# A change to a kernel

A Trainium2 kernel in raw Bass for eight cores. Each change is traced through the code before it is run; then its result is given, and at the end why.

## The inputs

From the reference program:

~~~python
D_MODEL = 1024
BATCH = 1
SEQ = 16384
DEPTH = 1
HEAD_DIM = 64
NSA_HEADS = 8
NSA_GROUPS = 2
NSA_REP = NSA_HEADS // NSA_GROUPS
CMP_BLOCK = 32
CMP_STRIDE = 16
CMP_HIDDEN = 256
SEL_BLOCK = 64
SEL_TOPK = 16
NSA_WINDOW = 512
NSA_QBLOCK = 128
SWA_HEADS = 8
SWA_KV_HEADS = 2
SWA_REP = SWA_HEADS // SWA_KV_HEADS
SWA_WINDOW = 128
SWA_QBLOCK = 128
D_FF = 4 * D_MODEL
NUM_BUCKETS = 32
MAX_DISTANCE = 1024
N_BIAS_HEADS = NSA_HEADS + SWA_HEADS
RMS_EPS = 1e-6
NSA_Q_DIM = NSA_HEADS * HEAD_DIM
NSA_KV_DIM = NSA_GROUPS * HEAD_DIM
SWA_Q_DIM = SWA_HEADS * HEAD_DIM
SWA_KV_DIM = SWA_KV_HEADS * HEAD_DIM
IN_SIZES = (NSA_Q_DIM,) + (NSA_KV_DIM,) * 6 + (3 * NSA_HEADS, SWA_Q_DIM, SWA_KV_DIM, SWA_KV_DIM, D_MODEL, D_MODEL)
IN_DIM = int(sum(IN_SIZES))
IN_OFFSETS = tuple(int(o) for o in np.cumsum(IN_SIZES)[:-1])
def setup_inputs(seed: int = 0) -> dict:
    key = jax.random.key(seed)
    ks = jax.random.split(key, 20)
    nrm = lambda k, shape, scale: jax.random.normal(k, shape, jnp.float32) * scale
    gain = lambda k: 1.0 + nrm(k, (DEPTH, D_MODEL), 0.05)
    cin = CMP_BLOCK * HEAD_DIM
    return {
        'x': nrm(ks[0], (BATCH, SEQ, D_MODEL), 1.0),
        'norm_mix_pre': gain(ks[1]),
        'norm_mix_post': gain(ks[2]),
        'norm_mlp_pre': gain(ks[3]),
        'norm_mlp_post': gain(ks[4]),
        'w_in': nrm(ks[5], (DEPTH, D_MODEL, IN_DIM), D_MODEL ** -0.5),
        'cmp_pos_k': nrm(ks[6], (DEPTH, CMP_BLOCK, HEAD_DIM), 0.5),
        'cmp_w1_k': nrm(ks[7], (DEPTH, cin, CMP_HIDDEN), cin ** -0.5),
        'cmp_w2_k': nrm(ks[8], (DEPTH, CMP_HIDDEN, HEAD_DIM), CMP_HIDDEN ** -0.5),
        'cmp_pos_v': nrm(ks[9], (DEPTH, CMP_BLOCK, HEAD_DIM), 0.5),
        'cmp_w1_v': nrm(ks[10], (DEPTH, cin, CMP_HIDDEN), cin ** -0.5),
        'cmp_w2_v': nrm(ks[11], (DEPTH, CMP_HIDDEN, HEAD_DIM), CMP_HIDDEN ** -0.5),
        'attn_sinks': nrm(ks[12], (DEPTH, SWA_HEADS), 0.5),
        'rel_bias': nrm(ks[13], (NUM_BUCKETS, N_BIAS_HEADS), 0.5),
        'w_up_nsa': nrm(ks[14], (DEPTH, NSA_Q_DIM, D_MODEL), NSA_Q_DIM ** -0.5),
        'w_up_swa': nrm(ks[15], (DEPTH, SWA_Q_DIM, D_MODEL), SWA_Q_DIM ** -0.5),
        'w_out': nrm(ks[16], (DEPTH, D_MODEL, D_MODEL), D_MODEL ** -0.5),
        'w_mlp_in': nrm(ks[17], (DEPTH, D_MODEL, D_FF), D_MODEL ** -0.5),
        'w_mlp_out': nrm(ks[18], (DEPTH, D_FF, D_MODEL), D_FF ** -0.5),
    }
~~~

## The kernel

This version passes the check below. Parts that the changes do not touch are left out, as marked.

~~~python
import contextlib
import numpy as np
import ml_dtypes
import concourse.bass as bass
import concourse.mybir as mybir
from concourse.bass_utils import run_bass_kernel_spmd
F32 = mybir.dt.float32
BF16 = mybir.dt.bfloat16
ALU = mybir.AluOpType
AF = mybir.ActivationFunctionType
NCORES = 8
S = 16384
D = 1024
NCH = S // 128
NOWN = 16
# ... lines 16 to 35 left out
class Pass:
    def __init__(self, idx, kind, j, g, n, p0):
        self.idx, self.kind, self.j, self.g, self.n, self.p0 = idx, kind, j, g, n, p0
        self.npair = (n + 1) // 2
        self.last = p0 + self.npair - 1
        self.then = [[] for _ in range(self.npair)]
    def width(self, pi):
        return min(2, self.n - 2 * pi)
class Work:
    def __init__(self, kind, ps=None, j=None, g=None, half=None):
        self.kind, self.ps, self.j, self.g, self.half = kind, ps, j, g, half
        self.no = None
class AttnPlan:
    def __init__(self):
        self.passes, self.pairs, self.by = [], [], {}
# ... lines 51 to 53 left out
        last = self.by["sel", NOWN - 1, 1]
        self.put(last, last.npair - 1, Work("norm", last), Work("fcopy", j=NOWN - 1),
# ... lines 56 to 58 left out
        for ps in self.passes:
            assert ps.idx < NOT or ps.idx - NOT in self.norm_of
            for w in [w for ws in ps.then for w in ws]:
# ... lines 62 to 67 left out
                elif w.kind in ("band", "trb"):
# ... lines 69 to 73 left out
                elif w.kind == "fcopy":
                    self.fcopy_after[w.j] = nn
    def run(self, kind, j, g, n):
        ps = Pass(len(self.passes), kind, j, g, n, len(self.pairs))
        self.passes.append(ps)
        self.by[kind, j, g] = ps
        self.pairs += [(ps, pi) for pi in range(ps.npair)]
        return ps
    def put(self, ps, pi, *work):
        ps.then[min(pi, ps.npair - 1)] += work
    def block(self, j):
        k, put = j + 1, self.put
        if k < NOWN:
            c, w, s = [], [], []
            for g in range(2):
                c.append(self.run("cmp", k, g, self.ch[k].nct))
                w.append(self.run("win", k, g, 5))
                s.append(self.run("swa", k, g, 2))
            put(w[0], 0, Work("band", c[0], half=0))
            if j >= 1:
                put(w[0], 1, Work("norm", self.by["sel", j - 1, 1]))
# ... lines 95 to 97 left out
            if j == 0:
                put(w[0], 1, Work("pick", self.by["cmp", 0, 0]))
                put(s[0], 0, Work("pick", self.by["cmp", 0, 1]))
# ... lines 101 to 112 left out
        S = [self.run("sel", j, g, self.ch[j].nkt) for g in range(2)]
        if k == NOWN:
            put(S[0], 1, Work("norm", self.by["sel", j - 1, 1]))
# ... lines 116 to 133 left out
def build():
    nc = bass.Bass("TRN2", target_bir_lowering=False)
    PE, DVE, ACT, POOL, SP = nc.tensor, nc.vector, nc.scalar, nc.gpsimd, nc.sync
    def inp(name, shape, dt=F32):
        return nc.dram_tensor(name, list(shape), dt, kind="ExternalInput")
# ... lines 139 to 180 left out
    kw_d = scratch("kw_d", [64, 16, 2, 640])
    vw_d = scratch("vw_d", [128, 16, 5, 2, 65])
    k2_d = scratch("k2_d", [64, 16, 2, 256])
# ... lines 184 to 189 left out
    def sem(name):
        return root.enter_context(nc.semaphore(name))
# ... lines 192 to 195 left out
        def ps(name, shape=(128, 512), dt=F32):
# ... lines 197 to 199 left out
    with root:
# ... lines 201 to 203 left out
        epst = sb("epst", [128, 1], F32)
        KT = sb("KT", [128, 2, S], BF16)
        KTf = KT[:].rearrange("p g s -> p (g s)")
        KC = sb("KC", [128, 2, 1024], BF16)
        uE0 = KC[:].rearrange("p g (a n) -> p (g a) n", n=EB)
        Wg = KTf[:, 0:S].rearrange("p (k a n) -> p k a n", k=8, a=2)
        Wu = KTf[:, S:S + S // 2].rearrange("p (a k n) -> p a k n", a=2, k=4)
        Wo = KTf[:, S + S // 2:2 * S].rearrange("p (k n) -> p k n", k=8)
        wg_cast, wuo_cast, w1_cast, w2_cast = sem("wg_cast"), sem("wuo_cast"), sem("w1_cast"), sem("w2_cast")
        wg_in, tab_cast, uE0_in = sem("wg_in"), sem("tab_cast"), sem("uE0_in")
        stage_end = sem("stage_end")
        n_stage = [0]
        def end_stage():
            n_stage[0] += 1
            for eng in (PE, DVE, ACT, POOL, SP):
                eng.drain().then_inc(stage_end, 1)
            for eng in (PE, DVE, ACT, POOL, SP):
                eng.wait_ge(stage_end, 5 * n_stage[0])
        init_done = sem("init_done")
        gn_in = sem("gn_in")
        esP = contextlib.ExitStack()
        sbP, psP = maker(esP)
        VAf = sbP("VAf", [128, NCH * 130 + 64], BF16)
        VA = VAf[:, 0:NCH * 130].rearrange("p (t g e) -> p t g e", g=2, e=65)
        GS = sbP("GS", [128, 16, 24], F32)
        VCf = sbP("VCf", [128, 8 * 130 + 64], BF16)
        VC = VCf[:, 0:8 * 130].rearrange("p (t g e) -> p t g e", g=2, e=65)
        band = sbP("band", [128, 8, 256], BF16)
        ident = sbP("ident", [128, 128], BF16)
        cmpm = sbP("cmpm", [128, 2, 128], BF16)
        cval = sbP("cval", [128, 1], F32)
        indic_in, const_in = sem("indic_in"), sem("const_in")
        uTw, WKw = sbP("uTw", [128, 8192], BF16), sbP("WKw", [128, 3072], BF16)
        BS = uTw[:].rearrange("p (i g c) -> p i g c", i=8, g=2)
        BA = WKw[:, 0:2048].rearrange("p (i g c) -> p i g c", i=2, g=2)
# ... lines 239 to 244 stand in the diff
        q_mm, q_copied = sem("c_q_mm"), [sem("c_q_act"), sem("c_q_dve")]
        wq_in = [sem("wq0_in"), sem("wq1_in")]
        xq = [sbQ(f"xq{i}", [128, 8, 512], F32) for i in range(2)]
        uq = [x[:].rearrange("p k n -> p (k n)").bitcast(BF16).rearrange("p (k n) -> p k n", k=8) for x in xq]
        uq_in = [sem("uq0_in"), sem("uq1_in")]
        QT = [(4 * half + hp, ob) for half in range(2) for ob in range(4) for hp in range(4)]
        NQA = 4
        qst = [uTw[:, 512 * n:512 * n + 512] for n in range(8)]
        def query(n, p_q):
            hp, ob = QT[n]
            for kc in range(8):
                mm = PE.matmul(p_q[:], WQ[hp // 4][:, kc, 128 * (hp % 4):128 * (hp % 4) + 128], uq[ob // 2][:, kc, 512 * (ob % 2):512 * (ob % 2) + 512],
                               start=(kc == 0), stop=(kc == 7))
            mm.then_inc(q_mm, 1)
        def stage_a():
            es = contextlib.ExitStack()
            sbA, psA = maker(es)
            WK = WKw[:].rearrange("p (k n) -> p k n", k=8)
            WV, WW = (sbA(n, [128, 8, w], BF16) for n, w in (("WV", 408), ("WW", 256)))
            hvs = sbA("hvs", [128, 16, 5], F32)
            xt = xq
            sq = WQ[1]
            uT = [uTw[:, 4096 * i:4096 * i + 4096].rearrange("p (k n) -> p k n", k=8) for i in range(2)]
            rs = [sbA(f"rs{i}", [128, 512], F32) for i in range(2)]
            stg = [t.rearrange("p (r n) -> p r n", r=16) for t in
                   (KC[:].rearrange("p g n -> p (g n)"), band[:].rearrange("p i n -> p (i n)"), QA00[:].rearrange("p s n -> p (s n)")[:, 0:2048])]
            kst = [sbA(f"kst{i}", [128, 640], BF16) for i in range(2)]
            k2st = [sbA(f"k2st{i}", [128, 256], BF16) for i in range(2)]
            vst = [sbA(f"vst{i}", [128, 5, 2, 65], BF16) for i in range(2)]
            v2st = [sbA(f"v2st{i}", [128, 2, 2, 65], BF16) for i in range(2)]
            p_st, p_kcn, p_vcn, p_ks, p_w, p_v0 = (psA(n) for n in ("p_st", "p_kcn", "p_vcn", "p_ks", "p_w", "p_v0"))
            p_v1 = psA("p_v1", [128, 2, 512])
            p_qa = [p_st, p_ks, p_vcn, p_kcn]
            NB = 32
# ... lines 279 to 324 left out
            def sp():
# ... lines 326 to 332 left out
                def store(tb):
# ... lines 334 to 339 left out
                    if tb % 2 == 1:
# ... lines 341 to 347 left out
                        for g in range(2):
                            SP.dma_start(out=kw_d.ap()[:, j, g, :], in_=kst[b][64 * g:64 * g + 64, :]).then_inc(own_out[b], 16)
                            SP.dma_start(out=k2_d.ap()[:, j, g, :], in_=k2st[b][64 * g:64 * g + 64, :]).then_inc(own_out[b], 16)
# ... lines 351 to 533 left out
                    mm.then_inc(v_mm, 1)
                PE.wait_ge(ln_done, NB)
                PE.wait_ge(stg_done, 2 * NB)
                PE.wait_ge(ks_copied, 2 * NB)
                PE.wait_ge(k2_copied, NB // 2)
                PE.wait_ge(wq_in[0], 16)
                PE.wait_ge(uq_in[0], 16)
                for n in range(NQA):
                    query(n, p_qa[n])
            with es:
                pool()
                sp()
                act()
                dve()
                pe()
                end_stage()
        def stage_c():
            es = contextlib.ExitStack()
            sbC, psC = maker(es)
            X2 = [sbC("X2a", [128, 8, 1024], BF16)[:], uq[0], uq[1]]
            X2.append(X2[0])
            W1 = [w[:].rearrange("p k (a n) -> p (k a) n", a=2) for w in WQ]
            W2 = [sbC(f"W2_{i}", [128, 2, 64], BF16) for i in range(2)]
            posc = [sbC(f"posc{i}", [128, 16], BF16) for i in range(2)]
            cb = [sbC(f"cb{i}", [128, 2], F32) for i in range(2)]
            G = [[sbC(f"G{m}{i}", [128, 512], BF16) for i in range(2)] for m in range(2)]
            p_h = [psC(f"p_h{i}") for i in range(3)]
            p_q = [psC(f"p_q{i}") for i in range(2)] + p_h[1:3]
            p_c, p_o, p_vo = psC("p_c", [128, 2]), psC("p_o"), psC("p_vo", [128, 4, 64])
            qst_out = [sem(f"qst{i}_out") for i in range(8)]
            gates_rooted = sem("c_gs")
            w_in = [sem("c_w0_in"), sem("c_w1_in")]
            x2_in, c_zero = [sem(f"x2_{i}_in") for i in range(4)], sem("c_zero")
            c_done, cb_done, h_done, g_done = sem("c_pos"), sem("c_cb"), sem("c_h"), sem("c_gelu")
            o_done, kc_copied, vc_copied = sem("c_o"), sem("c_kc_copied"), sem("c_vc_copied")
            KV = [(kv, g) for kv in range(2) for g in range(2)]
            def pool():
                POOL.memset(KC[0:64, :, 1023:1024], 0.0).then_inc(c_zero, 1)
                for i in range(2):
                    POOL.memset(G[1][i][:, 511:512], 0.0).then_inc(c_zero, 1)
                x2_load(0)
                POOL.wait_ge(q_mm, 16)
                w_load(0)
                POOL.wait_ge(q_mm, 24)
                x2_load(1)
                POOL.wait_ge(q_mm, 32)
                w_load(1)
                x2_load(2)
                POOL.wait_ge(h_done, 4)
                x2_load(3)
                POOL.wait_ge(c_zero, 3)
            def w_load(i):
                POOL.dma_start(out=W1[i], in_=w1c[i].ap().rearrange("(jp p) n -> p jp n", p=128)).then_inc(w_in[i], 16)
                POOL.dma_start(out=W2[i][:], in_=w2c[i].ap().rearrange("(hc p) d -> p hc d", p=128)).then_inc(w_in[i], 16)
                POOL.dma_start(out=posc[i][:], in_=posc_in[i].ap()).then_inc(w_in[i], 16)
            def sp():
                for n in range(32):
                    SP.wait_ge(q_copied[n % 2], n // 2 + 1)
                    q_store(n)
                for i in range(8):
                    SP.wait_ge(qst_out[i], 64)
                SP.wait_ge(tab_cast, 96)
                SP.dma_start(out=BW, in_=ntw_d.ap()).then_inc(tab_in, 16)
                SP.dma_start(out=BS, in_=nts_d.ap()).then_inc(tab_in, 16)
                SP.dma_start(out=BA, in_=nta_d.ap()).then_inc(ba_in, 16)
                SP.dma_start(out=band[:], in_=band_in.ap()).then_inc(band_sem, 16)
                SP.dma_start(out=QA00[0:64, 0, :].rearrange("p (r q) -> p r q", r=4),
                             in_=qn_d.ap().rearrange("(r d) t -> d r t", d=64)[:, 0:4, 0:128]).then_inc(qa00_in, 16)
            def q_store(n):
                hp, ob = QT[n]
                dst = (qn_d if hp < 4 else qs_d).ap()[128 * (hp % 4):128 * (hp % 4) + 128, 512 * ob:512 * ob + 512]
                SP.dma_start(out=dst, in_=qst[n % 8]).then_inc(qst_out[n % 8], 16)
            def x2_load(i):
                kv, g = KV[i]
                src = (kcnT, vcnT)[kv].ap()[64 * g:64 * g + 64].rearrange("p (ul b) n -> p b ul n", b=2)
                for b in range(2):
                    POOL.dma_start(out=X2[i][64 * b:64 * b + 64], in_=src[:, b]).then_inc(x2_in[i], 16)
            def act():
                ACT.preload_act_table_set("sigmoid_and_others")
                ACT.activation(GS[:], GS[:], AF.Sigmoid).then_inc(gates_rooted, 1)
                for n in range(NQA, 32, 2):
                    ACT.wait_ge(q_mm, n + 1)
                    if n >= 8:
                        ACT.wait_ge(qst_out[n % 8], 16 * (n // 8))
                    ACT.activation(qst[n % 8], p_q[n % 4][:], AF.Copy, scale=SCALE).then_inc(q_copied[0], 1)
                ACT.preload_act_table_set("gelu_apprx_tanh_and_others")
                ACT.wait_ge(c_zero, 3)
                for i, (kv, g) in enumerate(KV):
                    for nb in range(2):
                        n = 512 - nb
                        m = 2 * i + nb
                        for hc in range(2):
                            q = 2 * m + hc
                            ACT.wait_ge(h_done, q + 1)
                            ACT.wait_ge(cb_done, kv + 1)
                            if m >= 2:
                                ACT.wait_ge(o_done, m - 1)
                            ACT.activation(G[nb][hc][:, 0:n], p_h[q % 3][:, 0:n], AF.Gelu_apprx_tanh,
# ... lines 632 to 637 stand in the diff
                        DVE.wait_ge(qst_out[n % 8], 16 * (n // 8))
                    DVE.tensor_scalar(qst[n % 8], p_q[n % 4][:], SCALE, None, ALU.mult).then_inc(q_copied[1], 1)
                for i, (kv, g) in enumerate(KV):
                    if g == 0:
                        DVE.wait_ge(c_done, kv + 1)
                        DVE.tensor_copy(cb[kv][:], p_c[:]).then_inc(cb_done, 1)
                    for nb in range(2):
                        n0, n = nb * 512, 512 - nb
                        m = 2 * i + nb
                        DVE.wait_ge(o_done, m + 1)
                        if kv == 0:
                            DVE.tensor_copy(KC[0:64, g, n0:n0 + n], p_o[0:64, 0:n]).then_inc(kc_copied, 1)
                        else:
                            if nb == 0:
                                DVE.tensor_scalar(VC[:, 0, g, 0:64], p_vo[:, 0, :], cval[:, 0:1], None, ALU.mult)
                                DVE.tensor_copy(VC[:, 0, g, 64:65], cval[:])
                            t0 = 1 - nb
                            DVE.tensor_copy(VC[:, nb * 4 + t0:(nb + 1) * 4, g, 0:64], p_vo[:, t0:4]).then_inc(vc_copied, 1)
            def pe():
                for n in range(NQA, 32):
                    hp, ob = QT[n]
                    if n == 8:
                        PE.wait_ge(uq_in[1], 16)
                    if n == 16:
                        PE.wait_ge(wq_in[1], 16)
                    if n >= 8:
                        PE.wait_ge(q_copied[n % 2], n // 2 - 1)
                    query(n, p_q[n % 4])
                def hidden(i, nb):
                    kv = KV[i][0]
                    n0, n = nb * 512, 512 - nb
                    for hc in range(2):
                        q = 4 * i + 2 * nb + hc
                        if q >= 3:
                            PE.wait_ge(g_done, q - 2)
                        elif q:
# ... lines 674 to 689 left out
                            mm = PE.matmul(p_o[0:64, 0:n], W2[0][:, hc, :], G[nb][hc][:, 0:n], start=(hc == 0), stop=(hc == 1))
                    else:
                        if m > 4:
                            PE.wait_ge(vc_copied, m - 4)
                        for t4 in range(4):
                            for hc in range(2):
                                mm = PE.matmul(p_vo[:, t4, :], G[nb][hc][:, t4 * 128:(t4 + 1) * 128], W2[1][:, hc, :],
                                               start=(hc == 0), stop=(hc == 1))
                    mm.then_inc(o_done, 1)
                before = None
                for i, (kv, g) in enumerate(KV):
                    if g == 0:
                        PE.wait_ge(w_in[kv], 48)
                        if kv:
                            PE.wait_ge(cb_done, kv)
                        for hc in range(2):
                            for jp in range(16):
                                mm = PE.matmul(p_c[:, hc:hc + 1], W1[kv][:, jp, hc * 128:(hc + 1) * 128],
                                               posc[kv][:, jp:jp + 1], start=(jp == 0), stop=(jp == 15))
                        mm.then_inc(c_done, 1)
                    PE.wait_ge(x2_in[i], 32)
                    for nb in range(2):
                        hidden(i, nb)
                        if before:
                            second(*before)
                        before = (i, nb)
                second(*before)
            with es:
                pool()
                sp()
                act()
                dve()
                pe()
                end_stage()
        def stage_d():
# ... lines 725 to 734 stand in the diff
            PT = [sbD(f"PT{i}", [128, 1024], BF16) for i in range(3)]
            PC = sbD("PC", [128, 8, 512], BF16)
            score = [sbD(f"score{g}", [128, 310], F32) for g in range(2)]
            work, work2 = (sbD(n, [128, 310], F32) for n in ("work", "work2"))
            top, thr = sbD("top", [128, 16], F32), sbD("thr", [128, 1], F32)
            rs4, fac, rs4s = (sbD(n, [128, 4], F32) for n in ("rs4", "fac", "rs4s"))
            ntmp = work2[:, 0:256].rearrange("p (h d) -> p h d", h=4)
            Mtok = [sbD(f"Mtok{g}", [128, 5, 128], BF16) for g in range(2)]
            OT = [sbD(f"OT{i}", [128, 512], BF16) for i in range(NOT)]
            oacc = [[sbD(f"o{n}{p}", [128, 2, 4, 64], F32) for n in "ab"] for p in range(2)]
            oab = [sbD(f"oab{i}", [128, 512], BF16) for i in range(2)]
            oTs = [sbD(f"oTs{i}", [128, 4, 128], BF16) for i in range(2)]
            psS = [psD(f"psS{i}", [128, 2, 512]) for i in range(2)]
            psO = [psD(f"psO{i}") for i in range(2)]
            psN, psM = psD("psN"), psD("psM")
            trv = psN[:].bitcast(BF16)[:, 0:264].rearrange("p (h e) -> p h e", h=4)
            trf = psN[:].bitcast(BF16).rearrange("p (m c) -> p m c", m=8)
            trb = psM[:].bitcast(BF16).rearrange("p (m c) -> p m c", m=8)
            plan = AttnPlan()
            ch = plan.ch
            sink_in, b31_in_qa, d_zero = sem("d_sink_in"), sem("b31_in_qa"), sem("d_zero")
            esink_done = sem("esink_done")
            win_in, swa_in, at_in = ([sem(f"{n}{p}_in") for p in range(2)] for n in ("win", "swa", "at"))
            qa_in = [[qa00_in if p == g == 0 else sem(f"qa{p}{g}_in") for g in range(2)] for p in range(2)]
            s_done, exp_done, o_done = sem("scores_done"), sem("exp_done"), sem("o_done")
            evacuated = sem("psO_evacuated")
            n_full, n_free = sem("psN_full"), sem("psN_free")
            m_full, m_free = sem("psM_full"), sem("psM_free")
            step, mtok_done, fcopied = sem("dve_step"), sem("mtok_done"), sem("oacc_copied")
            o_out = [sem("oa_out"), sem("ob_out")]
            def qa_loads(j):
                return 16 * sum(ch[i].nseg for i in range(j % 2, j + 1, 2))
            def row(w, r):
                return w.ap()[r * 128:(r + 1) * 128, :]
            casts = [(wg_d.ap()[:, kc, a, :], row(w_g[a], kc), wg_cast) for kc in range(8) for a in range(2)]
            casts += [(wuo_d.ap()[:, r, :], row((w_upA, w_upB)[r // 4] if r < 8 else w_out, r % 4 if r < 8 else r - 8), wuo_cast)
                      for r in range(16)]
            casts += [(w1_d.ap()[:, kc, 1024 * q:1024 * q + 1024], row(w_m1, kc)[:, 1024 * q:1024 * q + 1024], w1_cast)
# ... lines 773 to 779 stand in the diff
                    POOL.memset(V2j[p][:, 260:324], 0.0).then_inc(d_zero, 1)
                for g in range(2):
                    POOL.memset(score[g][:], 0.0).then_inc(d_zero, 1)
                for g in range(2):
                    POOL.memset(Mtok[g][:], 0.0).then_inc(d_zero, 1)
                for p in range(2):
                    for g in range(2):
                        POOL.dma_start(out=QA[p][g][126:127, :, :], in_=b31_in.ap()[:, g]).then_inc(b31_in_qa, 16)
                for ps in plan.passes:
                    if ps.idx < len(casts):
                        POOL.wait_ge(o_done, ps.last + 1)
                        dst, src, cast_done = casts[ps.idx]
                        POOL.dma_start(out=dst, in_=src).then_inc(cast_done, 16)
            def sp():
                def qa_load(j, g):
                    for slot in range(ch[j].nseg):
                        SP.dma_start(out=QA[j % 2][g][0:64, slot, :].rearrange("p (r q) -> p r q", r=4),
                                     in_=qn_d.ap().rearrange("(r d) t -> d r t", d=64)[:, 4 * g:4 * g + 4, 128 * j:128 * j + 128]).then_inc(qa_in[j % 2][g], 16)
                def vw_load(j):
# ... lines 799 to 806 stand in the diff
                    SP.dma_start(out=atj[j % 2][:], in_=atab_in.ap()[:, j, :]).then_inc(at_in[j % 2], 16)
                def misc_load(j):
                    if j >= 2:
                        SP.wait_ge(mtok_done, 2 * (j - 2) + 2)
                        SP.wait_ge(o_done, plan.by["swa", j - 2, 1].last + 1)
                    kw_load(SP, j)
                    vw_load(j)
                    swa_load(j)
                    at_load(j)
                vw_load(0)
                qa_load(0, 1)
                swa_load(0)
                SP.dma_start(out=esink[:], in_=sinks_in.ap()).then_inc(sink_in, 16)
                at_load(0)
                qa_load(1, 0)
                qa_load(1, 1)
                misc_load(1)
                for ps in plan.passes:
                    if ps.kind == "sel" and ps.g == 0 and ps.j + 2 < NOWN:
                        misc_load(ps.j + 2)
                    for w in [w for ws in ps.then for w in ws]:
                        if w.kind == "fin":
                            SP.wait_ge(n_free, w.no + 1)
                            SP.dma_start(out=o_d[w.half].ap()[:, :, w.j * 128:(w.j + 1) * 128], in_=oTs[w.half][:]).then_inc(o_out[w.half], 16)
                    if ps.kind == "sel" and ps.j + 2 < NOWN:
                        SP.wait_ge(s_done, ps.last + 1)
                        qa_load(ps.j + 2, ps.g)
                    if ps is plan.by["sel", NOWN - 1, 0]:
                        SP.wait_ge(wg_cast, 16 * 16)
                        SP.wait_ge(s_done, ps.last + 1)
                        SP.dma_start(out=KTf[:, 0:S], in_=wg_d.ap().rearrange("p k a n -> p (k a n)")).then_inc(wg_in, 16)
                        SP.dma_start(out=uE0, in_=uo_d.ap()[:, :, 0:EB]).then_inc(uE0_in, 16)
                for ab in range(2):
                    SP.wait_ge(o_out[ab], 16 * NOWN)
                SP.wait_ge(wg_in, 16)
                SP.wait_ge(uE0_in, 16)
            def probs(ps, pi):
                if ps.kind == "cmp":
                    return PC[:, 2 * pi:2 * pi + ps.width(pi), :].rearrange("p t c -> p (t c)")
                return PT[(ps.p0 + pi) % 3][:, 0:512 * ps.width(pi)]
            def act():
                kw_load(ACT, 0)
                ACT.preload_act_table_set("exp_and_others")
                for ps, pi in plan.pairs:
                    q = ps.p0 + pi
                    ACT.wait_ge(s_done, q + 1)
                    if ps.kind == "cmp" and pi == 0 and ps.j + ps.g:
                        ACT.wait_ge(m_full, plan.band_of[ps.j - 1 + ps.g, 1 - ps.g, 1] + 1)
                    if q >= 3:
                        ACT.wait_ge(o_done, q - 2)
                    ACT.activation(probs(ps, pi), psS[q % 2][:, 0:ps.width(pi), :].rearrange("p a c -> p (a c)"),
                                   AF.Exp).then_inc(exp_done, 1)
                    if q == plan.by["win", 0, 0].last:
                        ACT.wait_ge(sink_in, 16)
                        ACT.activation(esink[:], esink[:], AF.Exp).then_inc(esink_done, 1)
            def pe():
# ... lines 863 to 868 stand in the diff
                            PE.wait_ge(b31_in_qa, 64)
                        elif ps.kind == "swa":
                            PE.wait_ge(swa_in[p], 48 * (j // 2 + 1))
                            PE.wait_ge(ba_in, 16)
                        else:
                            PE.wait_ge(qa_in[p][g], qa_loads(j))
                            if ps.kind == "win" and ps.j == ps.g == 0:
                                PE.wait_ge(tab_in, 32)
                            if ps.kind == "win":
                                PE.wait_ge(win_in[p], 32 * (j // 2 + 1))
                    if q >= 2:
                        PE.wait_ge(exp_done, q - 1)
                    for h2 in range(ps.width(pi)):
                        i = 2 * pi + h2
                        biased, ks = False, slice(i * 128, (i + 1) * 128)
                        if ps.kind == "sel":
                            k = 127 if i < ch[j].near0 else 126
                            lhsT, rhs = KT[0:k, g, ks], QA[p][g][0:k, 2 * i // 62, :]
# ... lines 887 to 901 stand in the diff
                        if biased:
                            mm = PE.matmul(psS[q % 2][:, h2, :], ident[:], bias, start=False, stop=True)
                    mm.then_inc(s_done, 1)
                def values(ps, pi):
                    q = ps.p0 + pi
                    p, g = ps.j % 2, ps.g
                    w = ps.width(pi)
                    if pi == 0 and ps.idx >= 2:
                        PE.wait_ge(evacuated, ps.idx - 1)
                    if pi == 0 and ps.kind == "win" and ps.j == ps.g == 0:
                        PE.wait_ge(d_zero, 4)
                    PE.wait_ge(exp_done, q + 1)
                    pr = probs(ps, pi)
                    for h2 in range(w):
                        i = 2 * pi + h2
                        e = (i * 2 + g) * 65
                        v = {"sel": VAf, "cmp": VCf, "win": VWj[p], "swa": V2j[p]}[ps.kind][:, e:e + 128]
                        mm = PE.matmul(psO[ps.idx % 2][:], v, pr[:, h2 * 512:(h2 + 1) * 512], start=(i == 0), stop=(i == ps.n - 1))
                    mm.then_inc(o_done, 1)
                PE.wait_ge(const_in, 48)
                PE.wait_ge(band_sem, 16)
                scores(0)
                scores(1)
                for ps, pi in plan.pairs:
                    if ps.p0 + pi + 2 < len(plan.pairs):
                        scores(ps.p0 + pi + 2)
                    values(ps, pi)
                    for w in ps.then[pi]:
                        if w.kind == "norm":
                            PE.wait_ge(evacuated, w.ps.idx + 1)
                            if w.no:
                                PE.wait_ge(n_free, w.no)
                            for h in range(4):
                                mm = PE.transpose(trv[:, h, 0:65], OT[w.ps.idx % NOT][0:65, h * 128:(h + 1) * 128], ident[0:65, 0:65])
                            mm.then_inc(n_full, 1)
                        elif w.kind == "band":
                            if w.no:
                                PE.wait_ge(m_free, w.no)
                            ns = ch[w.ps.j].nsel
                            for i in range(w.ps.n):
                                for a in range(2):
                                    h = 2 * w.half + a
                                    mm = PE.matmul(psM[:, 256 * a:256 * a + ns], PC[:, i, h * 128:(h + 1) * 128], band[:, i, 0:ns],
                                                   start=(i == 0 and a == 0), stop=(i == w.ps.n - 1 and a == 1))
                            mm.then_inc(m_full, 1)
                        elif w.kind == "trb":
                            PE.wait_ge(mtok_done, 2 * w.j + w.g + 1)
                            PE.wait_ge(m_free, w.no)
                            for s in range(ch[w.j].nseg):
                                mm = PE.transpose(trb[:, s, :], Mtok[w.g][:, s, :], ident[:])
                            mm.then_inc(m_full, 1)
                        elif w.kind == "fin":
                            PE.wait_ge(fcopied, 2 * w.j + w.half + 1)
                            PE.wait_ge(n_free, w.no)
                            for c4 in range(4):
# ... lines 957 to 962 stand in the diff
                    steps[0] += 1
                    DVE.wait_ge(step, steps[0])
                def normalize(ps, no):
                    kind = {"cmp": 0, "sel": 1, "win": 2, "swa": 3}[ps.kind]
                    DVE.wait_ge(n_full, no + 1)
                    if kind == 3:
                        DVE.wait_ge(esink_done, 1)
                        chained(DVE.tensor_tensor(rs4[:], trv[:, :, 64], esink[:, 4 * ps.g:4 * ps.g + 4], ALU.add))
                    else:
                        chained(DVE.tensor_scalar(rs4[:], trv[:, :, 64], 1e-30, None, ALU.max))
                    chained(DVE.reciprocal(fac[:], rs4[:]))
                    if kind != 3:
                        gv = GS[:, ps.j, :].rearrange("p (g r b) -> p g r b", g=2, r=4)[:, ps.g, :, kind]
                        chained(DVE.tensor_tensor(fac[:], fac[:], gv, ALU.mult))
                    acc = oacc[ps.j % 2][1 if kind == 3 else 0][:, ps.g]
                    fb = fac[:].unsqueeze(2).broadcast_to([128, 4, 64])
                    if kind in (0, 3):
                        if ps.j >= 2:
                            DVE.wait_ge(fcopied, 2 * (ps.j - 2) + 2)
                        DVE.tensor_tensor(acc, trv[:, :, 0:64], fb, ALU.mult).then_inc(n_free, 1)
                        DVE.wait_ge(n_free, no + 1)
                    else:
                        DVE.tensor_tensor(ntmp, trv[:, :, 0:64], fb, ALU.mult).then_inc(n_free, 1)
                        DVE.wait_ge(n_free, no + 1)
                        chained(DVE.tensor_tensor(acc, acc, ntmp, ALU.add))
                def block_scores(ps, half, no):
                    sc = score[ps.g][:, 0:ch[ps.j].nsel]
                    r2 = rs4s[:, 2 * half:2 * half + 2]
                    DVE.wait_ge(m_full, no + 1)
                    chained(DVE.tensor_scalar(r2, psM[:].rearrange("p (a c) -> p a c", a=2)[:, :, 0], 1e-30, None, ALU.max))
                    chained(DVE.reciprocal(r2, r2))
                    p0, p1 = (psM[:, 256 * a:256 * a + ch[ps.j].nsel] for a in range(2))
                    if half == 0:
                        if ps.j == ps.g == 0:
                            DVE.wait_ge(d_zero, 6)
                        chained(DVE.tensor_scalar(sc, p0, rs4s[:, 0:1], None, ALU.mult))
                    else:
                        chained(DVE.scalar_tensor_tensor(sc, p0, rs4s[:, 2:3], sc, ALU.mult, ALU.add))
                    DVE.scalar_tensor_tensor(sc, p1, rs4s[:, 2 * half + 1:2 * half + 2], sc, ALU.mult, ALU.add).then_inc(m_free, 1)
                    DVE.wait_ge(m_free, no + 1)
                def pick(j, g):
                    n = 62 * ch[j].nseg
                    DVE.wait_ge(at_in[j % 2], 16 * (j // 2 + 1))
                    chained(DVE.tensor_tensor(work[:, 0:n], score[g][:, 0:n], atj[j % 2][:, 0:n], ALU.add))
                    chained(DVE.max(top[:, 0:8], work[:, 0:n]))
                    chained(DVE.match_replace(work2[:, 0:n], top[:, 0:8], work[:, 0:n], -1e9))
                    chained(DVE.max(top[:, 8:16], work2[:, 0:n]))
                    chained(DVE.tensor_scalar(thr[:], top[:, 15:16], -4096.0, None, ALU.max))
                    if j:
                        DVE.wait_ge(m_full, plan.trb_of[j - 1, g] + 1)
                    else:
                        DVE.wait_ge(d_zero, 8)
                    DVE.tensor_scalar(Mtok[g][:, 0:ch[j].nseg, 64:126], work[:, 0:n].rearrange("p (m c) -> p m c", c=62),
                                      thr[:, 0:1], NEG, ALU.is_lt, ALU.mult).then_inc(mtok_done, 1)
                    DVE.wait_ge(mtok_done, 2 * j + g + 1)
                for ps, pi in plan.pairs:
                    if pi == ps.npair - 1:
                        DVE.wait_ge(o_done, ps.last + 1)
                        if ps.idx >= NOT:
                            DVE.wait_ge(n_full, plan.norm_of[ps.idx - NOT] + 1)
                        DVE.tensor_copy(OT[ps.idx % NOT][0:65, :], psO[ps.idx % 2][0:65, :]).then_inc(evacuated, 1)
                    for w in ps.then[pi]:
                        if w.kind == "norm":
                            normalize(w.ps, w.no)
                        elif w.kind == "band":
                            block_scores(w.ps, w.half, w.no)
                        elif w.kind == "pick":
# ... lines 1030 to 1035 stand in the diff
                            DVE.tensor_copy(QA[w.j % 2][w.g][64:126, 0:ns, :].rearrange("p s (h q) -> p s h q", h=4),
                                            trb[64:126, 0:ns, :].unsqueeze(2).broadcast_to([62, ns, 4, 128])).then_inc(m_free, 1)
                            DVE.wait_ge(m_free, w.no + 1)
                        elif w.kind == "fcopy":
                            DVE.wait_ge(n_free, plan.fcopy_after[w.j])
                            for ab in range(2):
                                if w.j:
                                    DVE.wait_ge(n_full, plan.fin_of[w.j - 1, ab] + 1)
                                DVE.tensor_copy(oab[ab][:], oacc[w.j % 2][ab][:].rearrange("p g h d -> p (g h d)")).then_inc(fcopied, 1)
                            DVE.wait_ge(fcopied, 2 * w.j + 2)
                        elif w.kind == "fin":
                            DVE.wait_ge(n_full, w.no + 1)
                            if w.j:
                                DVE.wait_ge(o_out[w.half], 16 * w.j)
                            DVE.tensor_copy(oTs[w.half][:], trf[:, 0:4, :]).then_inc(n_free, 1)
            with es:
                pool()
                sp()
                act()
                dve()
                pe()
                end_stage()
        def stage_ef():
            es = contextlib.ExitStack()
            sb1, ps1 = maker(es)
            NE = 2048 // EB
            W1m = sb1("W1m", [128, 8, 4096], BF16)
            W2m = [KTf[:, f * S:(f + 1) * S].rearrange("p (c n) -> p c n", c=32) for f in range(2)]
            uE = [uE0, sb1("uE1", [128, 8, EB], BF16)]
            oE = sb1("oE", [128, 2, 4, EB], BF16)
            GH = sb1("GH", [128, 32, EB], BF16)
            G = GH[:].rearrange("p (s a) n -> p s a n", a=2)
            xo = [sb1(f"xoE{i}", [128, 8, EB], F32) for i in range(2)]
            tE = [sb1(f"tE{i}", [128, 2, EB], F32) for i in range(2)]
            yT = sb1("yT", [128, 8, EB], BF16)
# ... lines 1071 to 1460 left out
def prep_inputs(inputs):
# ... lines 1462 to 1489 left out
    swa = [[8 + 4 * g + h for h in range(4)] for g in range(2)]
    nt_sel = np.stack([np.stack([_bias_table(relx, 7 - i, nsa[g], 0, 1 << 30) for g in range(2)], axis=1) for i in range(8)], axis=1)
    nt_win = np.stack([_bias_table(relx, 4, nsa[g], 0, 512) for g in range(2)], axis=1)
    nt_swa = np.stack([np.stack([_bias_table(relx, 1 - i, swa[g], 0, 128) for g in range(2)], axis=1) for i in range(2)], axis=1)
# ... lines 1494 to 1547 left out
~~~

## The check

Each version is built for the chip and then run in the instruction-level simulator with its race detector on. The run must end, and the outputs must be finite and agree with the reference within bounds. A version can fail by a data race, a semaphore race, a deadlock, NaN or inf, wrong values, a read of memory that it has not written, or a refusal by the build. The simulator fills memory that was never written with NaN and refuses most reads of bytes that still belong to an earlier tile.

## Change 1, to the kernel above

~~~diff
--- before.py
+++ after.py
@@ -239,6 +239,7 @@
         BW = WKw[:, 2048:3072].rearrange("p (g c) -> p g c", g=2)
         QA00 = sbP("QA00", [128, 5, 512], BF16)
         tab_in, ba_in, band_sem, qa00_in = sem("d_tab_in"), sem("d_ba_in"), sem("band_in"), sem("qa00_in")
+        pad_zero = sem("pad_zero")
         esQ = contextlib.ExitStack()
         sbQ, _ = maker(esQ)
         WQ = [sbQ("WQ0", [128, 8, 512], BF16), sbQ("WQ1", [128, 8, 512], BF16)]
@@ -632,6 +633,8 @@
                                            bias=cb[kv][:, hc:hc + 1]).then_inc(g_done, 1)
                 ACT.wait_ge(gates_rooted, 1)
             def dve():
+                DVE.memset(KC[64:128], 0.0).then_inc(pad_zero, 1)
+                DVE.memset(QA00[64:126, 0, :], 0.0).then_inc(pad_zero, 1)
                 for n in range(NQA + 1, 32, 2):
                     DVE.wait_ge(q_mm, n + 1)
                     if n >= 8:
@@ -725,10 +728,10 @@
             es = contextlib.ExitStack()
             sbD, psD = maker(es)
             QA = [[QA00 if p == g == 0 else sbD(f"QA{p}{g}", [128, 5, 512], BF16) for g in range(2)] for p in range(2)]
-            QS = [sbD(f"QS{p}", [64, 2, 512], BF16) for p in range(2)]
-            KWj = [sbD(f"KWj{p}", [64, 2, 640], BF16) for p in range(2)]
+            QS = [sbD(f"QS{p}", [128, 2, 512], BF16) for p in range(2)]
+            KWj = [sbD(f"KWj{p}", [128, 2, 640], BF16) for p in range(2)]
             VWj = [sbD(f"VWj{p}", [128, 5 * 130 + 64], BF16) for p in range(2)]
-            K2j = [sbD(f"K2j{p}", [64, 2, 256], BF16) for p in range(2)]
+            K2j = [sbD(f"K2j{p}", [128, 2, 256], BF16) for p in range(2)]
             V2j = [sbD(f"V2j{p}", [128, 2 * 130 + 64], BF16) for p in range(2)]
             atj = [sbD(f"atj{p}", [128, 310], BF16) for p in range(2)]
             esink = sbD("esink", [128, 8], F32)
@@ -773,7 +776,8 @@
                       for kc in range(8) for q in range(4)]
             casts += [(w2_d.ap()[:, :, hc, :], row(w_m2, hc).rearrange("p (f n) -> p f n", f=2), w2_cast) for hc in range(32)]
             def kw_load(eng, j):
-                eng.dma_start(out=KWj[j % 2][:], in_=kw_d.ap()[:, j]).then_inc(win_in[j % 2], 16)
+                eng.dma_start(out=KWj[j % 2][0:64], in_=kw_d.ap()[:, j]).then_inc(win_in[j % 2], 16)
+            pads = [(kind, j, g) for j in range(2) for g in range(2) for kind in ("cmp", "win", "swa")]
             def pool():
                 for p in range(2):
                     POOL.memset(VWj[p][:, 650:714], 0.0).then_inc(d_zero, 1)
@@ -799,8 +803,8 @@
                     SP.dma_start(out=VWj[j % 2][:, 0:650], in_=vw_d.ap()[:, j].rearrange("p t g e -> p (t g e)")).then_inc(win_in[j % 2], 16)
                 def swa_load(j):
                     p = j % 2
-                    SP.dma_start(out=K2j[p][:], in_=k2_d.ap()[:, j]).then_inc(swa_in[p], 16)
-                    SP.dma_start(out=QS[p][:].rearrange("p g (r q) -> p (g r) q", r=4),
+                    SP.dma_start(out=K2j[p][0:64], in_=k2_d.ap()[:, j]).then_inc(swa_in[p], 16)
+                    SP.dma_start(out=QS[p][0:64].rearrange("p g (r q) -> p (g r) q", r=4),
                                  in_=qs_d.ap().rearrange("(r d) t -> d r t", d=64)[:, :, 128 * j:128 * j + 128]).then_inc(swa_in[p], 16)
                     SP.dma_start(out=V2j[p][:, 0:260], in_=v2_d.ap()[:, j].rearrange("p t g e -> p (t g e)")).then_inc(swa_in[p], 16)
                 def at_load(j):
@@ -863,6 +867,8 @@
                 def scores(q):
                     ps, pi = plan.pairs[q]
                     p, g, j = ps.j % 2, ps.g, ps.j
+                    if pi == 0 and j < 2 and ps.kind != "sel":
+                        PE.wait_ge(pad_zero, 2 + pads.index((ps.kind, j, g)))
                     if pi == 0:
                         if ps.kind == "sel":
                             PE.wait_ge(m_free, plan.trb_of[j, g] + 1)
@@ -887,15 +893,15 @@
                             biased = i >= ch[j].near0
                             bias = BS[:, i - ch[j].near0, g, :] if biased else None
                         elif ps.kind == "cmp":
-                            lhsT, rhs = KC[0:64, g, ks], QA[p][g][0:64, 0, :]
+                            lhsT, rhs = KC[0:126, g, ks], QA[p][g][0:126, 0, :]
                             biased = i == ps.n - 1
                             bias = cmpm[:, j % 2, :].unsqueeze(1).broadcast_to([128, 4, 128])
                         elif ps.kind == "win":
-                            lhsT, rhs = KWj[p][0:64, g, ks], QA[p][g][0:64, 0, :]
+                            lhsT, rhs = KWj[p][0:126, g, ks], QA[p][g][0:126, 0, :]
                             biased = True
                             bias = BW[:, g, :] if i == 0 else BS[:, i + 3, g, :]
                         else:
-                            lhsT, rhs = K2j[p][0:64, g, ks], QS[p][0:64, g, :]
+                            lhsT, rhs = K2j[p][0:126, g, ks], QS[p][0:126, g, :]
                             biased = True
                             bias = BA[:, i, g, :]
                         mm = PE.matmul(psS[q % 2][:, h2, :], lhsT, rhs, start=True, stop=not biased)
@@ -957,6 +963,14 @@
                                 mm = PE.transpose(trf[:, c4, :], oab[w.half][:, c4 * 128:(c4 + 1) * 128], ident[:])
                             mm.then_inc(n_full, 1)
             def dve():
+                for kind, j, g in pads:
+                    if kind == "swa":
+                        DVE.memset(K2j[j][64:126, g, :], 0.0)
+                        DVE.memset(QS[j][64:126, g, :], 0.0).then_inc(pad_zero, 1)
+                    elif kind == "win":
+                        DVE.memset(KWj[j][64:126, g, :], 0.0).then_inc(pad_zero, 1)
+                    elif j + g:
+                        DVE.memset(QA[j][g][64:126, 0, :], 0.0).then_inc(pad_zero, 1)
                 steps = [0]
                 def chained(ins):
                     ins.then_inc(step, 1)
@@ -1030,6 +1044,7 @@
                             pick(w.ps.j, w.ps.g)
                         elif w.kind == "trb":
                             DVE.wait_ge(m_full, w.no + 1)
+                            DVE.wait_ge(s_done, plan.by["win", w.j, w.g].last + 1)
                             if w.j >= 2:
                                 DVE.wait_ge(s_done, plan.by["sel", w.j - 2, w.g].last + 1)
                             ns = ch[w.j].nseg
~~~

### Trace

1. The hunks, in order.
 - Shared scope: a new semaphore `pad_zero`.
 - Stage C `dve()`: `KC[64:128]` and `QA00[64:126, 0, :]` are memset to 0, each with +1.
 - Stage D allocation: `QS`, `KWj` and `K2j` go from 64 to 128 partitions.
 - `kw_load` and `swa_load` now target `[0:64]`. A list `pads` of 12 entries appears.
 - `scores`: a `pad_zero` wait for `j < 2` and non-`sel` kinds. The cmp, win and swa operands become `0:126`.
 - Stage D `dve()`: the memset loop over `pads`.
 - DVE `trb`: an added wait on `s_done` for the win pass of the same (j, g).

2. Space. Free sizes are unchanged and only the partition counts grow. A tile of fewer partitions already reserves its bytes on all 128, so no byte is added per partition. One semaphore is added. The total of semaphores cannot be formed because declarations are left out; the Trainium skill gives 256 per core.

3. Operand legality. The memsets start at partition 64 and cover 64 or 62 partitions of SBUF in bf16, on DVE. The matmuls take lhsT `[126, 128]` and rhs `[126, 512]`, both starting at partition 0, with output in `psS[q % 2][:, h2, :]` of 512 fp32, one bank. The sel branch already uses `k = 126`. Starts and stops are unchanged, and the bias matmul with `ident` still closes the group. This closes.

4. The `pad_zero` counts. `pads` runs j, then g, then kind: cmp00, win00, swa00, cmp01, win01, swa01, cmp10, win10, swa10, cmp11, win11, swa11.
 - Stage C leaves 2.
 - cmp00 (index 0) has no memset in D because `elif j + g` is false; PE waits for 2, already there.
 - win00 increments to 3; PE waits for 2+1 = 3.
 - swa00 has two memsets and one increment: 4, wait 4.
 - cmp01: 5, wait 5. win01: 6, wait 6. cmp10 (index 6): 8, wait 8. swa11 (index 11): 13, wait 13.
 All increments come from DVE in program order, so each value has one meaning. No clear exists. This closes, both as hang and as ambiguity.

5. Does the single increment in the swa entry cover `K2j[j][64:126, g, :]` as well? The increment sits on the later `QS` memset. The PSUM page of the Trainium skill says VectorE queues are strict FIFO and that an engine-attached update fires on completion. The two memsets are consecutive outputs on one in-order datapath. The passing code also rests on such an order: in stage C, `tensor_scalar(VC[:, 0, g, 0:64], p_vo[:, 0, :], ...)` has no increment, and PE's `vc_copied` wait before rewriting `p_vo` is met by the later `tensor_copy`. That is a WAR case, so it supports rather than proves the RAW case; a small doubt remains.

6. Who writes each newly read byte first?
 - `KC` rows 64:126: all 2048 columns are zeroed in stage C, and `end_stage` drains every engine before D.
 - `QA00` rows 64:126, slot 0: zeroed in stage C. Slot 0 is the only slot cmp and win read.
 - `QA[p][g]` otherwise: zeroed at cmp entries 01, 10, 11. win(j, g) comes after cmp(j, g) both in `pads` and in the pass order, so its larger wait covers this.
 - `KWj[j]` and `K2j[j]`, `QS[j]`: one half per g, and each pass reads only its own g.
 Rows 126 and 127 are not read by these matmuls. Rows 0:64 keep their load waits. No unwritten read is left.

7. Stage C overlap. Stage A uses KC and QA00 as `stg`. Could its stores still be reading when DVE clears rows 64:128? The stage A store waits are left out. Yet `x2_load(0)` reads `kcnT` on POOL at the start of C with no wait beyond the stage end, and the POOL memset of `KC[0:64, :, 1023:1024]` overwrites part of that same staging tile just as early. Those accesses require the stage A stores to have landed. Inside C, DVE later copies to `KC[0:64]` and SP's DMA fills `QA00[0:64, 0, :]`; the partitions are disjoint from the memsets.

8. Stage D loads beside memsets. `kw_load(ACT, 0)` and the swa loads of `K2j` and `QS` write partitions 0:64 while DVE writes 64:126: disjoint. The b31 DMA writes partition 126 only. Reloads for j >= 2 touch only 0:64 of the three K/Q buffers, so the zeros persist to j = 15.

9. Values. For j >= 2, `QA[p][g][64:126, 0, :]` holds the masks that trb(j-2, g) copied: 0 or `NEG`. `NEG` is left out, but it passes through bf16 `Mtok` and a transpose in the working sel path. The matching K rows are zero, so a finite mask adds zero. Were `NEG` infinite, the `ALU.mult` by `NEG` in `pick` would already have made 0 times inf wherever `ALU.is_lt` gave 0. The scores keep their values.

10. The new hazard: trb(j, g) overwrites rows 64:126 that cmp(j, g) and win(j, g) now read. The added line is `DVE.wait_ge(s_done, plan.by["win", w.j, w.g].last + 1)`. `s_done` rises once per pair in PE order, and cmp(j, g) precedes win(j, g) in `self.pairs`, so reaching win's last pair covers both. The old readers, sel(j-2, g), keep their wait.
 In the other direction, cmp(j+2, g) must read after trb(j, g) wrote. sel(j, g) waits `m_free` to `plan.trb_of[j, g] + 1`, and cmp(j+2) is run in block(j+1), after sel(j). PE passes that wait first, with lookahead not altering the pair order. Both directions close.
 The WAW between the pad memset and trb on QA is ordered through PE: the memset's `pad_zero`, then cmp's scores, then `s_done`.

11. Can the added wait hang? PE's loop issues `scores(q + 2)` before `values(q)` and its works. The printed placement of band(c[0], half 0) is after win pair 0; at that point win's third and last pair (5 tiles, 3 pairs) has been scored. A trb needs the pick, which needs both band halves, so it follows. For g = 1 the placement is in left-out lines. DVE's trb first waits `m_full` from PE's transpose of the same work item, so PE has already issued every score ahead of it. A stall would need trb(j, 1) to sit before win(j, 1) pair 0; bands read the whole of PC, so they follow cmp's last pair, and pick and trb come after that. For j = 0 the printed picks sit in win(1, 0) and swa(1, 0), run in block(0), long after win(0, g). No cycle is seen.

12. KC is refilled by `uE0` after sel(15, 0) scores; all cmp passes precede sel(15) on PE, so the wider KC read is ordered too. Late scores such as win(15, 1) touch QA, not KC.

13. Weighing. No fault follows from the printed lines. The riskiest new access is the read of mask rows 64:126 of QA by cmp and win against the trb copy; the added `s_done` wait closes it. What remains is the shared increment of step 5, the hidden trb placement, and the semaphore total. The forecast is a pass.

Verdict before the run: it passes the check (chance of passing: 87 in 100).

### Result

The version passed the check. It also gave the right result on a Trainium2 chip.

## Why change 1 passed

A near version failed with a data race:

~~~text
RaceCondition: Serialization hazard (Pool instruction with Q7 core 0 writing SBUF partitions 64-79 then Pool instruction with Q7 core 4 writing SBUF partitions 64-79): the earlier instruction is Pool instruction #56 and engine Pool is only synchronized with Pool instructions through #53 when the current instruction issues; two Q7 cores both reading, or both writing, the same 16 SBUF partitions at the same time can corrupt data and hang the Pool engine (seen on trn2 hardware). Make the Pool engine wait for the earlier instruction's completion before it issues the current one.
Earlier instruction:
[cut]
~~~

From that version to this one:

~~~diff
--- before.py
+++ after.py
@@ -571,6 +571,4 @@
             def pool():
                 POOL.memset(KC[0:64, :, 1023:1024], 0.0).then_inc(c_zero, 1)
-                POOL.memset(KC[64:128], 0.0).then_inc(pad_zero, 1)
-                POOL.memset(QA00[64:126, 0, :], 0.0).then_inc(pad_zero, 1)
                 for i in range(2):
                     POOL.memset(G[1][i][:, 511:512], 0.0).then_inc(c_zero, 1)
@@ -636,4 +634,6 @@
                 ACT.wait_ge(gates_rooted, 1)
             def dve():
+                DVE.memset(KC[64:128], 0.0).then_inc(pad_zero, 1)
+                DVE.memset(QA00[64:126, 0, :], 0.0).then_inc(pad_zero, 1)
                 for n in range(NQA + 1, 32, 2):
                     DVE.wait_ge(q_mm, n + 1)
~~~

The easiest place to break was the zeroing of the padding rows. The near version put both memsets, `KC[64:128]` and `QA00[64:126, 0, :]`, in stage C's `pool()`, after `POOL.memset(KC[0:64, :, 1023:1024], 0.0)`. Its message names two Pool instructions writing partitions 64-79, the earlier by Q7 core 0 and the later by core 4. In a Pool instruction the cores are counted from the operand's start partition, so the memsets starting at 64 give 64-79 to core 0, while one starting at 0, such as `G[1][i][:, 511:512]`, gives them to core 4. That memset follows with no wait between. The pair is likely `QA00[64:126, 0, :]` and the first `G` memset; the printed part gives no operands. The rule comes from the message; the GPSIMD page adds that consecutive Pool instructions are no barrier between cores.

This version issues the two memsets as `DVE.memset(KC[64:128], 0.0)` and `DVE.memset(QA00[64:126, 0, :], 0.0)`, so in stage C no Pool write starting at 64 precedes the `G` memsets.

On the read side, `PE.wait_ge(pad_zero, ...)` holds the first reads and `DVE.wait_ge(s_done, plan.by["win", w.j, w.g].last + 1)` keeps `trb` from overwriting rows 64:126 early.

The trace in hindsight. The forecast was right; steps 4, 6 and 10 decided it, closing the counts 2 to 13, the first writers and the overwrite of QA.

Step 3 noted that the memsets are on DVE but did not ask what Pool would have done with a start at partition 64, so the near version's hazard went unnamed. Step 5's shared increment and step 11's `trb` placement, which rested on left-out lines, are settled for the checker by the pass, as is the semaphore total; step 7 argued from left-out store waits by neighbouring accesses. The one run reported on a chip was right; it does not prove every ordering there.

To carry over. When memsets of upper partitions are added, check the issuing engine: on Pool, neighbouring instructions with different start partitions can have different Q7 cores both reading, or both writing, one 16-partition block, and then need a completion wait or an explicit drain between them.
